# A change to a kernel

A Trainium2 kernel in raw Bass. Each change is traced through the code before it is run; then its result is given, and at the end why.

## The inputs

From the reference program:

~~~python
D_MODEL = 1024
BATCH = 1
SEQ = 256
DEPTH = 1
GRID_W = 64
D_MIX = D_MODEL
EPS = 1e-6
CONV_W = 256
CONV_K = 3
NA_HEADS = 4
NA_DH = 64
NA_W = NA_HEADS * NA_DH
NA_KH = 8
NA_KW = 16
GDN_HEADS = 4
GDN_DK = 128
GDN_DV = 128
GDN_W = GDN_HEADS * GDN_DV
GDN_CONV_K = 3
GDN_CHUNK = 64
GDN_QKV = 2 * GDN_HEADS * GDN_DK + GDN_W
IN_SPLITS = (CONV_W, CONV_W, CONV_W, NA_W, NA_W, NA_W, GDN_QKV, GDN_W, 2 * GDN_HEADS, 2 * GDN_HEADS)
D_IN = 3 * CONV_W + 3 * NA_W + GDN_QKV + GDN_W + 4 * GDN_HEADS
N_GROUPS = 4
EXPERTS_PER_GROUP = 8
N_EXPERTS = N_GROUPS * EXPERTS_PER_GROUP
TOP_K = 2
D_EXPERT = 512
MOE_BLOCK = 256
GLA_HEADS = 4
GLA_DK = 64
GLA_DV = 128
GLA_RANK = 16
GLA_TAU = 16.0
GLA_CHUNK = 64
MOBA_HEADS = 8
MOBA_HD = 64
MOBA_BLOCK = 256
MOBA_TOPK = 3
MOBA_QCHUNK = 64
ROPE_THETA = 10000.0
MIX_WIDTH = GLA_HEADS * GLA_DV + MOBA_HEADS * MOBA_HD
IN_WIDTH = sum(IN_SPLITS_2)
PEER_HEADS = 8
PEER_NKEYS = 128
PEER_N = PEER_NKEYS * PEER_NKEYS
PEER_QDIM = 256
def setup_inputs(seed=0):
    out = dict(first_inputs(seed))
    for name, value in second_inputs(seed + 1).items():
        if name != "x":
            out[name + "_2"] = value
    return out
def setup_inputs(seed=0):
    import zlib
    import numpy as np
    out = dict(_drawn_inputs(seed))
    spreads = {}
    factors = {'norm_mix_w': 4.188,
     'norm_ffn_w': 3.7,
     'na_rpb': 7.917,
     'gdn_a_log': 2.82,
     'gdn_norm_w': 8.0,
     'router_group_b': 8.0,
     'router_expert_b': 28.648,
     'norm1_w_2': 3.247,
     'gla_b_alpha_2': 3.115,
     'gla_out_norm_w_2': 6.069,
     'moba_q_norm_w_2': 8.0,
     'moba_k_norm_w_2': 8.0,
     'mix_scale_2': 16.398,
     'norm2_w_2': 64.0,
     'peer_w_query_2': 3.62,
     'peer_subkeys_2': 3.635,
     'peer_u_2': 4.283,
     'peer_v_2': 3.717}
    for name, (base, spread) in spreads.items():
        noise = np.random.default_rng([zlib.crc32(name.encode()), seed]).standard_normal(out[name].shape)
        drawn = base * np.exp(spread * noise) if base else spread * noise
        out[name] = __import__('jax').numpy.asarray(drawn.astype(out[name].dtype))
    for name, factor in factors.items():
        out[name] = (out[name] * factor).astype(out[name].dtype)
    return out
~~~

## The kernel

This version passes the check below. Parts that the changes do not touch are left out, as marked.

~~~python
from contextlib import ExitStack
import numpy as np
import concourse.bass as bass
from concourse import mybir
F32 = mybir.dt.float32
U32 = mybir.dt.uint32
ALU = mybir.AluOpType
ACT = mybir.ActivationFunctionType
AX = mybir.AxisListType
P = 128
T = 256
TT = T // P
D = 1024
KC = D // P
EPS = 1e-6
NEG = -1e30
N_MOD = 6 * D // 512
CONV_W = 256
NA_H, NA_DH = 4, 64
ROW_W, N_ROWS = 64, T // 64
NA_KW, NA_KH = 16, 8
N_DR, N_DC = 2 * NA_KH - 1, 2 * NA_KW - 1
GH, GD = 4, 128
LEVELS = 7
# ... lines 25 to 30 stand in the diff
S_OPS = 13
CAP = 64
D_EXP = 512
# ... lines 34 to 41 stand in the diff
    a = _off
    _off += n
    return a
# ... lines 45 to 49 left out
C_LVL = _take(2 * LEVELS * P)
C_IOTA = _take(P)
# ... lines 52 to 56 left out
def shape_constants():
    c = np.zeros((P, NCONST), np.float32)
    i = np.arange(P)
    c[:, C_ID:C_ID + P] = np.eye(P)
# ... lines 61 to 81 left out
def window_selector():
# ... lines 83 to 85 left out
    for c in range(ROW_W):
        for k in range(ROW_W):
            if start[c] <= k < start[c] + NA_KW:
                e[k - c + NA_KW - 1, c, k] = 1.0
            else:
                e[N_DC, c, k] = NEG
    return e.reshape(N_DC + 1, ROW_W * ROW_W)
class Count:
    def __init__(self, eng, sem, base=0):
        self.eng, self.sem, self.base, self.n = eng, sem, base, 0
    def at(self, base):
# ... lines 97 to 103 left out
def two_blocks(nc, io):
    ctx = ExitStack()
    with ctx:
        def sb(name, shape, dt=F32):
            return ctx.enter_context(nc.sbuf_tensor(name, shape, dt))
        def sem(name):
            return ctx.enter_context(nc.semaphore(name))
# ... lines 111 to 123 stand in the diff
        def W(at, *shape):
            n = 1
            for s in shape:
                n *= s
            assert at + n <= WORK
            v = work[:, at:at + n]
            if len(shape) == 2:
                v = v.rearrange("p (a b) -> p a b", a=shape[0])
            if len(shape) == 3:
                v = v.rearrange("p (a b c) -> p a b c", a=shape[0], b=shape[1])
            return v
        def half_of(h):
            return slice(64 * (h % 2), 64 * (h % 2) + 64)
        _s = [0]
        def S(n):
            a = _s[0]
            _s[0] += n
            assert _s[0] <= 512
# ... lines 142 to 144 left out
        ab1 = W(9216, 2, D)
        h_tok = W(0, TT, D)
# ... lines 147 to 168 left out
        X = W(GD0 + 1024, TT, 4, P)
# ... lines 170 to 210 left out
        y2 = W(0, TT, D)
# ... lines 212 to 229 left out
        a_ms = W(2048, 2 * TT * AH)
        a_rs = W(2112, 2 * TT * AH)
        qT = hT[:, 0:AH // 2, :]
# ... lines 233 to 264 stand in the diff
        conv_a = S(6)
        conv_g = S(36)
        cT = S(8)
# ... lines 268 to 287 left out
        ps = [ctx.enter_context(nc.psum_tensor(f"ps{i}", [P, 512], F32)) for i in range(8)]
        scratch_bias = nc.dram_tensor("bias_scratch", [NA_H * N_DR, ROW_W * ROW_W], F32).ap()
        landed = [sem(f"landed{i}") for i in range(RING)]
        w_used = sem("w_used")
        pe_done = sem("pe_done")
        evac = sem("evac")
# ... lines 294 to 327 left out
        gd_op = sem("gd_op")
        y_ready = sem("y_ready")
        mix_ready = sem("mix_ready")
# ... lines 331 to 338 stand in the diff
        rt_exp = sem("rt_exp")
        masks_ready = sem("masks_ready")
        flag_ready = sem("flag_ready")
# ... lines 342 to 361 left out
        a_in = sem("a_in")
        a_rt = sem("a_rt")
        a_op = sem("a_op")
# ... lines 365 to 381 stand in the diff
        w_in_v = io["w_in"].rearrange("(k p) n -> p k n", p=P)
        w_ada_v = io["w_ada"].rearrange("(k p) n -> p k n", p=P)
        w_out_v = io["w_out"].rearrange("(k p) n -> p k n", p=P)
# ... lines 385 to 388 left out
        N_HEAD = len(tiles)
        N_MOE = 3 * N_EXP
# ... lines 391 to 393 left out
        w_out2_v = io["w_out_2"].rearrange("(k p) n -> p k n", p=P)
        w_q_v = io["peer_w_query"].rearrange("(k p) n -> p k n", p=P)
        tiles2 = [w_in2_v[:, :, a:a + 512] for a in (1552, 2064, 0, 512, 1024, 2576)]
# ... lines 397 to 407 stand in the diff
            sp.dma_start(cT, io["c"]).then_inc(in_start, 16)
            sp.dma_start(consts[:, :], io["consts"]).then_inc(in_start, 16)
            sp.dma_start(sel_w[0:32, :], io["window"]).then_inc(in_bias0, 16)
            sp.dma_start(rpb[0:N_DC + 1, :], io["na_rpb"]).then_inc(in_bias0, 16)
            sp.dma_start(nw[:, :], io["norm_mix_w"].to_broadcast([P, D])).then_inc(in_nw, 16)
            sp.dma_start(ab1.rearrange("p a d -> p (a d)"), io["b_ada"][:, 0:2 * D].to_broadcast([P, 2 * D]))\
                .then_inc(in_ada, 16)
            for i in range(RING):
                sp.dma_start(slot(i), tiles[i]).then_inc(landed[i], 16)
            sp.dma_start(mod[:, :, :].rearrange("p a d -> p (a d)"), io["b_ada"][:, 2 * D:6 * D].to_broadcast([P, 4 * D]))\
                .then_inc(in_ada, 16)
            sp.dma_start(conv_a, io["conv_a_w"]).then_inc(in_small, 16)
            sp.dma_start(conv_g, io["gdn_conv_w"]).then_inc(in_small, 16)
            sp.dma_start(a_log, io["gdn_a_log"].to_broadcast([P, 8])).then_inc(in_small, 16)
            sp.dma_start(dt_b, io["gdn_dt_bias"].to_broadcast([P, 8])).then_inc(in_small, 16)
            sp.dma_start(tail_w[:, :, 0:16], w_in_v[:, :, 3584:3600]).then_inc(in_tail, 16)
            sp.wait_ge(bias_ready, 1)
            sp.dma_start(scratch_bias, bias_rows[0:NA_H * N_DR, :]).then_inc(bias_out, 16)
            sp.wait_ge(bias_out, 16)
            sp.dma_start(gn_w[:, :], io["gdn_norm_w"].to_broadcast([P, P])).then_inc(in_small, 16)
            for r in range(N_ROWS):
                src = scratch_bias.rearrange("(h a) (c k) -> c h a k", h=NA_H, c=ROW_W)[
                    :, :, NA_KH - 1 - r:NA_KH - 1 - r + N_ROWS, :]
                for h in range(NA_H):
                    dst = na_bias[(r % 2) * ROW_W:(r % 2 + 1) * ROW_W, r // 2, h, :]
                    sp.dma_start(dst.rearrange("p (a k) -> p a k", a=N_ROWS), src[:, h, :, :]).then_inc(bias_in, 16)
            for i in range(RING, len(tiles)):
                sp.wait_ge(w_used, i - RING + 1)
                sp.dma_start(slot(i), tiles[i]).then_inc(landed[i % RING], 16)
            with sp.Fori(0, N_EXP // 2) as i:
                for l in range(6):
                    sp.wait_ge(w_used, i * 6 + (N_HEAD + l - RING + 1))
                    e = i * 2 + l % 2
                    v = (w1_v, w3_v, w2_v)[l // 2]
                    sl = (N_HEAD + l) % RING
                    sp.dma_start(slot(sl, 1024 if l >= 4 else 512), v[e, :, :, :]).then_inc(landed[sl], 16)
            for i in range(len(tiles2)):
# ... lines 445 to 450 stand in the diff
                sp.dma_start(out_v[:, t, :], x[:, t, :]).then_inc(out_done, 16)
            sp.wait_ge(out_done, 32)
        @block.scalar
        def _(act):
            n = [0]
            def o(ins):
                n[0] += 1
                ins.then_inc(act_n, 1)
            def sync():
                act.wait_ge(act_n, n[0])
# ... lines 461 to 472 left out
            o(act.activation(g_t3[:, :], g_t2, ACT.Exp, scale=-1.0))
# ... lines 474 to 478 left out
            act.sem_inc(gab_act, 1)
# ... lines 480 to 482 left out
            act.sem_inc(silu_ready, 1)
            for t in range(TT):
                act.wait_ge(na_sc, t + 1)
                for h in range(NA_H):
                    o(act.activation(na_p[:, h, :], na_p[:, h, :], ACT.Exp, bias=na_nm[:, h:h + 1],
                                     accum_out=na_s[:, h:h + 1]))
                sync()
                act.sem_inc(na_exp, 1)
# ... lines 491 to 493 left out
            act.sem_inc(sq_ready, 1)
# ... lines 495 to 502 left out
            act.sem_inc(gab_act, 1)
            for d in range(2):
                for t in range(TT):
# ... lines 506 to 510 left out
                    act.sem_inc(d_out, 1)
                for lv in range(1, LEVELS):
                    for t in range(TT):
                        jb = GD_JOB + GD_JOBS * d + 10 + 6 * (lv - 1) + t
                        act.wait_ge(pe_done, jb + 1)
                        act.activation(tU[:, t, :, :].rearrange("p a b -> p (a b)"), ps[jb % 8][:, :],
                                       ACT.Copy).then_inc(u_copied, 1)
# ... lines 518 to 521 left out
            act.activation(e4, e4, ACT.Exp).then_inc(rt_exp, 1)
            act.wait_ge(rt_logits, 2)
            act.activation(gt[:, :, 0:1], gt[:, :, 0:1], ACT.Exp).then_inc(rt_exp, 1)
            act.wait_ge(flag_ready, 1)
            many = act.value_load(flag[0:1, 0:1], min_val=0, max_val=1)
            with act.If(many == 0):
                with act.Fori(0, N_EXP // 4) as i:
                    for p in range(2):
                        jb = 2 + 12 * p
                        act.wait_ge(f_done, i * 24 + (jb + 1))
                        act.activation(sil, ps[jb % 8][:, :], ACT.Silu).then_inc(f_act, 1)
            with act.Else():
                with act.Fori(0, N_EXP // 2) as i:
                    for u in range(2):
                        for c in range(2):
                            act.wait_ge(s_done, i * 16 + (8 * u + c + 1))
                            act.activation(sil_d[:, 2 * c:2 * c + 2, :],
                                           ps[c][:, :].rearrange("p (a b) -> p a b", a=2), ACT.Silu).then_inc(s_act, 1)
# ... lines 540 to 543 left out
            for i, (dst, f) in enumerate(((gv, ACT.Copy), (ggate, ACT.Silu))):
                for t in range(TT):
                    jb = B2_JOB + 7 + 2 * i + t
                    act.wait_ge(pe_done, jb + 1)
                    act.activation(dst[:, t, :], ps[jb % 8][:, :], f).then_inc(v_copied, 1)
            act.wait_ge(z_in, 1)
            act.activation(ge, ge, ACT.Exp, scale=-1.0).then_inc(z_act, 1)
# ... lines 551 to 553 left out
            act.activation(ge, gb_, ACT.Exp).then_inc(b_act, 1)
            act.wait_ge(b_in, 2)
            act.activation(ge, gb_, ACT.Exp, scale=-1.0).then_inc(b_act, 1)
            act.wait_ge(b_in, 3)
            act.activation(ge, ge, ACT.Exp).then_inc(b_act, 1)
            for t in range(TT):
                act.wait_ge(a_op, t + 1)
                kw = (t + 1) * P
                for h in range(AH):
                    o(act.activation(sc[:, h, 0:kw], sc[:, h, 0:kw], ACT.Exp, bias=na_nm[:, h:h + 1],
                                     accum_out=na_s[:, h:h + 1]))
                sync()
                act.sem_inc(a_exp, 1)
# ... lines 567 to 589 stand in the diff
            w = [0]
            def bank():
                if j[0] >= 8:
                    pe.wait_ge(evac, j[0] - 7)
                return ps[j[0] % 8]
            def full(ins):
                ins.then_inc(pe_done, 1)
                j[0] += 1
            def emptied():
                pe.wait_ge(evac, j[0])
            def weight_tile():
                i = w[0]
                pe.wait_ge(landed[i % RING], 16 * (i // RING + 1))
                w[0] += 1
                return slot(i)
            def transposes_to_hT():
                for t in range(TT):
                    for g in range(2):
                        b = bank()
                        for c in range(4):
                            k = 4 * g + c
                            last = pe.transpose(b[:, c * P:(c + 1) * P], h_tok[:, t, k * P:(k + 1) * P], ident)
# ... lines 612 to 640 left out
            def used():
                pe.wait_ge(pe_done, j[0])
                pe.sem_inc(w_used, 1)
# ... lines 644 to 673 left out
            pe.wait_ge(pe_done, j[0])
            pe.sem_inc(tail_used, 1)
# ... lines 676 to 809 left out
            pe.wait_ge(pe_done, j[0])
            pe.sem_inc(tail_used, 1)
# ... lines 812 to 821 left out
            with pe.If(many == 0):
# ... lines 823 to 843 left out
                with pe.Fori(0, N_EXP // 4) as i:
                    done.at(i * 24 + 2)
                    for p in range(2):
                        for r in range(2):
                            b = fbank()
                            for u in range(2):
                                wi = N_HEAD + 6 * p + 2 * r + u
                                pe.wait_ge(landed[wi % RING], i * 32 + 16 * (wi // RING + 1))
# ... lines 852 to 858 left out
                            pe.sem_inc(w_used, 2)
# ... lines 860 to 870 left out
                        for n in range(2):
                            b = fbank()
                            for u in range(2):
                                wi = N_HEAD + 6 * p + 4 + u
                                pe.wait_ge(landed[wi % RING], i * 32 + 16 * (wi // RING + 1))
# ... lines 876 to 882 left out
                        pe.sem_inc(w_used, 2)
# ... lines 884 to 890 left out
            with pe.Else():
                with pe.Fori(0, N_EXP // 2) as i:
                    for u in range(2):
                        for r in range(2):
                            wi = N_HEAD + 2 * r + u
                            pe.wait_ge(landed[wi % RING], i * 16 + 16 * (wi // RING + 1))
# ... lines 897 to 905 left out
                        pe.wait_ge(landed[wi % RING], i * 16 + 16 * (wi // RING + 1))
# ... lines 907 to 916 left out
                        if u:
                            pe.wait_ge(s_done, i * 16 + (jb + 1))
                            pe.sem_inc(w_used, 6)
# ... lines 920 to 944 left out
            pe.wait_ge(evac, gr_job)
# ... lines 946 to 963 left out
            def scores(t):
                kw = (t + 1) * P
                for g in range(4):
                    b = bank()
                    h0 = 4 * (g // 2) + g % 2
                    for h in (h0, h0 + 2):
                        at = (h - h0) // 2 * T
# ... lines 971 to 1040 left out
            def queries():
                wt = weight_tile()
                for c in range(2):
                    b = bank()
# ... lines 1045 to 1087 stand in the diff
            pool.dma_start(nw[:, :], io["norm_ffn_w"].to_broadcast([P, D])).then_inc(in_nw2, 16)
            pool.wait_ge(tail_used, 1)
            pool.dma_start(tail_w[:, :, :], io["router_w"].rearrange("(k p) n -> p k n", p=P)).then_inc(in_tail2, 16)
            pool.wait_ge(x1_ready, 1)
            pool.dma_start(rb, io["router_b"].to_broadcast([P, 36])).then_inc(in_route, 16)
            pool.wait_ge(nw_used, 2)
            pool.dma_start(nw[:, :], io["final_norm_w"].to_broadcast([P, D])).then_inc(in_nw2, 16)
            pool.dma_start(mod[:, 0, :], io["norm1_w_2"].to_broadcast([P, D])).then_inc(in_nw3, 16)
# ... lines 1096 to 1100 left out
            pool.dma_start(small[:, 320:448], io["gla_out_norm_w"].to_broadcast([P, P])).then_inc(b2_small, 16)
            pool.dma_start(small[:, 448:512], io["moba_q_norm_w"].to_broadcast([P, AD])).then_inc(b2_small, 16)
            pool.dma_start(mod[:, 3, 0:AD], io["moba_k_norm_w"].to_broadcast([P, AD])).then_inc(b2_small, 16)
            pool.wait_ge(nw_used, 3)
            pool.dma_start(nw[:, :], io["mix_scale"].to_broadcast([P, D])).then_inc(in_nw2, 16)
            pool.wait_ge(nw_used, 4)
# ... lines 1107 to 1134 stand in the diff
            j = [0]
            norms = [0]
            def o(ins):
                n[0] += 1
                ins.then_inc(dve_n, 1)
            def sync():
                if n[0]:
                    dve.wait_ge(dve_n, n[0])
            def post(s):
                sync()
                dve.sem_inc(s, 1)
            def job():
                dve.wait_ge(pe_done, j[0] + 1)
                return ps[j[0] % 8]
            def empty(*_):
                sync()
                j[0] += 1
                dve.sem_inc(evac, 1)
            def bc(ap, shape):
                return ap.to_broadcast(shape)
            def rms_scale(squares=h_tok):
                for t in range(TT):
                    o(dve.tensor_tensor_reduce(out=squares[:, t, :], in0=x[:, t, :], in1=x[:, t, :], scale=1.0 / D,
# ... lines 1158 to 1292 left out
            for c in range(4):
# ... lines 1294 to 1297 left out
                dve.sem_inc(l2_in, 1)
# ... lines 1299 to 1320 left out
            for d in range(2):
                neg = consts[:, (C_NEGF if d == 0 else C_NEGB):(C_NEGF if d == 0 else C_NEGB) + P]
                for t in range(TT):
# ... lines 1324 to 1326 left out
                    dve.sem_inc(d_in, 1)
# ... lines 1328 to 1353 left out
                for lv in range(1, LEVELS):
# ... lines 1355 to 1360 left out
                    for t in range(TT):
# ... lines 1362 to 1365 left out
                        if lv < LEVELS - 1:
                            dve.sem_inc(gd_op, 1)
# ... lines 1368 to 1374 left out
                dve.sem_inc(gd_op, 1)
# ... lines 1376 to 1378 left out
                dve.sem_inc(gd_op, 1)
# ... lines 1380 to 1404 left out
                dve.sem_inc(gd_op, 1)
# ... lines 1406 to 1442 left out
            dve.sem_inc(nw_used, 1)
# ... lines 1444 to 1512 left out
            with dve.If(many == 0):
# ... lines 1514 to 1525 left out
                def fempty():
                    own.wait()
                    dve.sem_inc(f_free, 1)
                def selection(c, q):
# ... lines 1530 to 1536 left out
                    dve.sem_inc(p_ready, 1)
# ... lines 1538 to 1542 left out
                dve.sem_inc(f_free, 8)
# ... lines 1544 to 1549 left out
                with dve.Fori(0, N_EXP // 4) as i:
# ... lines 1551 to 1556 left out
                    for p in range(2):
# ... lines 1558 to 1560 left out
                        dve.sem_inc(f_free, 1)
# ... lines 1562 to 1584 left out
            with dve.Else():
                dve.sem_inc(s_free, 8)
# ... lines 1587 to 1591 left out
                with dve.Fori(0, N_EXP // 2) as i:
                    own.at(i * per)
                    f(dve.tensor_copy(g4[:, :, 0:2], G[:, :, bass.ds(i * 2, 2)]))
                    for u in range(2):
                        for c in range(2):
                            dve.wait_ge(s_act, i * 4 + (2 * u + c + 1))
                            dve.sem_inc(s_free, 1)
                        for c in range(2):
# ... lines 1600 to 1603 left out
                            dve.sem_inc(s_free, 1)
                        for t in range(TT):
                            for n2 in range(2):
# ... lines 1607 to 1612 left out
                                dve.sem_inc(s_free, 1)
# ... lines 1614 to 1620 left out
            dve.sem_inc(moe_done, 1)
# ... lines 1622 to 1626 left out
            def norm_weight(m):
# ... lines 1628 to 1633 left out
                dve.sem_inc(nw_used, 1)
                to_hT()
            norm_weight(16)
            two = lambda b: b[:, :].rearrange("p (a b) -> p a b", a=2)
# ... lines 1638 to 1655 left out
            for m, wn in enumerate((small[:, 448:512], mod[:, 3, 0:AD])):
                half = qk_heads[:, m * TT * AH:(m + 1) * TT * AH, :]
# ... lines 1658 to 1798 left out
            for t in range(TT):
                o(dve.tensor_tensor(hd(y2[:, t, 0:512]), hd(y2[:, t, 0:512]),
                                    bc(small[:, 320:448].unsqueeze(1), [P, 4, P]), ALU.mult))
# ... lines 1802 to 1805 left out
            o(dve.reciprocal(rstd[:, 0:8], rstd[:, 0:8]))
            sync()
            for t in range(TT):
                o(dve.tensor_tensor(hd(y2[:, t, 0:512]), hd(y2[:, t, 0:512]),
                                    bc(rstd[:, 4 * t:4 * t + 4].unsqueeze(2), [P, 4, P]), ALU.mult))
            sync()
            dve.wait_ge(in_nw2, 48)
            for t in range(TT):
                o(dve.tensor_tensor(y2[:, t, :], y2[:, t, :], nw[:, :], ALU.mult))
            post(h_ready)
            dve.sem_inc(nw_used, 1)
            to_hT()
            for nn in range(2):
                for t in range(TT):
                    b = job()
                    o(dve.tensor_tensor(x[:, t, nn * 512:(nn + 1) * 512], x[:, t, nn * 512:(nn + 1) * 512], b[:, :],
                                        ALU.add))
# ... lines 1823 to 1928 stand in the diff
    from concourse.bass_utils import run_bass_kernel_spmd as _run
    f = {k: np.asarray(v) for k, v in inputs.items()}
    rows = lambda a: np.ascontiguousarray(a.reshape(1, -1))
    arrays = {
        "x": f["x"][0],
        "c": np.ascontiguousarray(f["c"].reshape(KC, P).T),
        "consts": shape_constants(),
# ... lines 1936 to 1941 left out
        "conv_a_w": np.ascontiguousarray(f["conv_a_w"][0].reshape(3, 2, P).transpose(2, 1, 0).reshape(P, 6)),
        "gdn_conv_w": np.ascontiguousarray(f["gdn_conv_w"][0].reshape(3, 12, P).transpose(2, 1, 0).reshape(P, 36)),
        "gdn_a_log": rows(f["gdn_a_log"]),
        "gdn_dt_bias": rows(f["gdn_dt_bias"]),
        "gdn_norm_w": f["gdn_norm_w"],
        "na_rpb": np.concatenate([f["na_rpb"][0].reshape(NA_H * N_DR, N_DC).T,
                                  np.ones((1, NA_H * N_DR), np.float32)]),
        "w_out": f["w_out"][0],
        "router_w": np.concatenate([f["router_group_w"][0], f["router_expert_w"][0]], axis=1),
        "router_b": np.concatenate([f["router_group_b"], f["router_expert_b"]], axis=1),
# ... lines 1952 to 1954 left out
        "final_norm_w": rows(f["final_norm_w"]),
# ... lines 1956 to 1958 left out
        "gla_b_alpha": np.ascontiguousarray(f["gla_b_alpha_2"][0].reshape(2, P).T),
# ... lines 1960 to 1962 left out
        "mix_scale": f["mix_scale_2"],
        "w_out_2": f["w_out_2"][0],
# ... lines 1965 to 1972 stand in the diff
    for name, a in arrays.items():
        a = np.ascontiguousarray(a)
        feed[name + "_d"] = a
        io[name] = nc.dram_tensor(name + "_d", a.shape, mybir.dt.from_np(a.dtype), kind="ExternalInput").ap()
    io["out"] = nc.dram_tensor("out_d", (T, D), F32, kind="ExternalOutput").ap()
    two_blocks(nc, io)
    r = _run(nc, [feed], core_ids=[0])
    return r.results[0]["out_d"].reshape(1, T, D)
~~~

## The check

Each version is built for the chip and then run in the instruction-level simulator with its race detector on. The run must end, and the outputs must be finite and agree with the reference within bounds. A version can fail by a data race, a semaphore race, a deadlock, NaN or inf, wrong values, a read of memory that it has not written, or a refusal by the build. The simulator fills memory that was never written with NaN and refuses most reads of bytes that still belong to an earlier tile.

## Change 1, to the kernel above

~~~diff
--- before.py
+++ after.py
@@ -25,6 +25,7 @@
 W_IN_TILES = 7
 N_EXP, N_GRP, EPG = 32, 4, 8
 B2_JOB = 190
+Q_JOB = 247
 GD_JOB = 72
 GD_JOBS = 8 + 2 + 6 * (LEVELS - 2) + 4 + 7
 F_OPS = 2 + 2 * 19
@@ -34,8 +35,16 @@
 LH, LDK, LDV, CH = 4, 64, 128, 64
 AH, AD = 8, 64
 PH, PK, PTOP = 8, 128, 16
-U_RING, V_RING = 8, 16
 RING = 6
+NPAIR = PK // 2
+GTOK = 8
+NGRP = T // GTOK
+HALF_J = PK // 2
+UV_RING = 4
+EXP_AFTER = (30, 41)
+PICKS_AT = 44
+G0_FROM = 45
+G1_FROM = 1
 _off = 0
 def _take(n):
     global _off
@@ -111,13 +120,14 @@
         ring = sb("ring", [P, RING, 4096])
         x = sb("x", [P, TT, D])
         hT = sb("hT", [P, KC, T])
-        mod = sb("mod", [P, 4, D])
-        nw = sb("nw", [P, D])
         consts = sb("consts_sb", [P, NCONST])
         tail_w = sb("tail_w", [P, KC, 36])
         small = sb("small", [P, 512])
         WORK = 15664
-        work = sb("work", [P, WORK])
+        big = sb("big", [P, 5 * D + WORK])
+        mod = big[:, 0:4 * D].rearrange("p (a d) -> p a d", a=4)
+        nw = big[:, 4 * D:5 * D]
+        work = big[:, 5 * D:5 * D + WORK]
         ident = consts[:, C_ID:C_ID + P]
         u_inc = consts[:, C_UINC:C_UINC + P]
         l_inc = consts[:, C_LINC:C_LINC + P]
@@ -233,32 +243,26 @@
         kT = mod[:, 1, :].rearrange("p (b n) -> p b n", n=T)
         sc = W(8192, AH, T)
         pT = W(2048, AH, 2, P)
-        NG = PH // 2
-        qpT = W(2048, 16, T)
-        s_all = W(6144, TT, 16 * PK).rearrange("p t (c k) -> p t c k", k=PK)
-        subT = W(10240, 16, PK)
-        cand = W(12288, 2 * TT, 16, 16)
-        oh = W(13312, 2 * TT, 16, 16)
-        sv = W(14336, 4 * TT, 16)
-        si = W(14464, 4 * TT, 16).bitcast(U32)
-        sif = W(14592, 4 * TT, 16)
-        tv = W(14720, 2 * TT, 16)
-        ti = W(14784, 2 * TT, 16).bitcast(U32)
-        tj = W(14848, 2 * TT, 16).bitcast(U32)
-        tif = W(14912, 2 * TT, 16)
-        tjf = W(14976, 2 * TT, 16)
-        e0 = W(15040, 2 * TT, 16)
-        e1 = W(15104, 2 * TT, 16)
-        gates = W(15168, 2, TT, 32)
-        idx_all = W(15296, 2, TT, 32).bitcast(U32)
-        idx_cur = W(15424, TT, 16).bitcast(U32)
-        dots = W(15456, TT, 16)
-        gel = W(15488, TT, 16)
-        w_cur = W(15520, TT, 16)
-        gsum = W(15552, 2 * TT)
-        junk = W(2048, 2, D)
-        diag = W(4096, 4, P)
-        zeros = W(4608, P)
+        qpT = W(0, 16, T)
+        subT = W(4096, 16, PK)
+        picks = W(4096, TT, 3, P)
+        tj = W(4864, PH, 16).bitcast(U32)
+        tif = W(4992, PH, 16)
+        tjf = W(5120, PH, 16)
+        gsum = W(5248, TT, PH)
+        sv = W(6144, 2 * PH, 16)
+        si = W(6400, 2 * PH, 16).bitcast(U32)
+        sif = W(6656, 2 * PH, 16)
+        tv = W(6912, PH, 16)
+        ti = W(7040, PH, 16).bitcast(U32)
+        s_all = W(7168, TT, 16 * PK).rearrange("p t (c k) -> p t c k", k=PK)
+        cand = W(11264, PH, 16, 16)
+        oh = W(13312, PH, 16, 16)
+        ohi = W(11264, 2 * GTOK, P).rearrange("p (b t) i -> p b t i", b=2)
+        ohj = W(13312, 2 * GTOK, HALF_J).rearrange("p (b t) j -> p b t j", b=2)
+        idxT = consts[:, C_LVL:C_LVL + 3 * T].rearrange("p (c t) -> p c t", c=3)
+        act_half = [ring[:, 0:4, :].rearrange("p a (j t) -> p (a j) t", t=T),
+                    big[:, 0:HALF_J * T].rearrange("p (j t) -> p j t", t=T)]
         mixT = hT
         gn_w = W(9024, P)
         ones = consts[:, C_ONE:C_ONE + P]
@@ -331,8 +335,6 @@
         x1_ready = sem("x1_ready")
         out_done = sem("out_done")
         in_route = sem("in_route")
-        zeros_ready = sem("zeros_ready")
-        gathers = sem("gathers")
         in_nw2 = sem("in_nw2")
         in_tail2 = sem("in_tail2")
         rt_logits = sem("rt_logits")
@@ -365,17 +367,20 @@
         a_exp = sem("a_exp")
         x3_ready = sem("x3_ready")
         in_sub = sem("in_sub")
+        q_copied = sem("q_copied")
         e_in = sem("e_in")
         e_act = sem("e_act")
+        uv_landed = [sem(f"uv_landed{i}") for i in range(UV_RING)]
+        u_done = sem("u_done")
+        v_done = sem("v_done")
+        gelu_done = sem("gelu_done")
+        picks_ready = sem("picks_ready")
         idx_ready = sem("idx_ready")
-        idx_copied = sem("idx_copied")
-        u_landed = [sem(f"u_landed{i}") for i in range(U_RING)]
-        v_landed = [sem(f"v_landed{i}") for i in range(V_RING)]
-        u_free = sem("u_free")
-        v_free = sem("v_free")
-        gelu_done = sem("gelu_done")
-        w_ready = sem("w_ready")
-        diag_ready = sem("diag_ready")
+        ohi_ready = sem("ohi_ready")
+        ohj_raw = sem("ohj_raw")
+        ohj_ready = sem("ohj_ready")
+        g_done = sem("g_done")
+        g_free = sem("g_free")
         p_done = sem("p_done")
         p_taken = sem("p_taken")
         block = ctx.enter_context(nc.Block())
@@ -397,11 +402,10 @@
         tiles2 += [w_out2_v[:, :, n * 512:(n + 1) * 512] for n in range(2)]
         tiles2 += [w_q_v[:, :, n * 512:(n + 1) * 512] for n in range(4)]
         def slot(i, cols=512):
-            return ring[:, i % RING, :].rearrange("p (k n) -> p k n", n=cols)
-        def u_ring(k):
-            return ring[:, 3 + k % U_RING // 4, k % 4 * D:(k % 4 + 1) * D]
-        def v_ring(k):
-            return ring[:, (5 + k // 4) % RING, k % 4 * D:(k % 4 + 1) * D]
+            return ring[:, (i + 1) % RING, :].rearrange("p (k n) -> p k n", n=cols)
+        def uv_slot(i):
+            q = i % UV_RING
+            return ring[:, 4 + q // 2, (q % 2) * 2 * D:(q % 2 + 1) * 2 * D]
         @block.sync
         def _(sp):
             sp.dma_start(x[:, :, :], io["x"].rearrange("(a p) d -> p a d", p=P)).then_inc(in_start, 16)
@@ -445,6 +449,15 @@
                 n2 = N_HEAD + N_MOE + i
                 sp.wait_ge(w_used, n2 - RING + 1)
                 sp.dma_start(slot(n2), tiles2[i]).then_inc(landed[n2 % RING], 16)
+            for i in range(2 * NPAIR):
+                if i < UV_RING:
+                    sp.wait_ge(w_used, N_HEAD + N_MOE + 7 + i // 2)
+                elif i < NPAIR + UV_RING:
+                    sp.wait_ge(u_done, i - UV_RING + 1)
+                else:
+                    sp.wait_ge(v_done, i - NPAIR - UV_RING + 1)
+                src = io["peer_u"][i] if i < NPAIR else io["peer_v"][i - NPAIR]
+                sp.dma_start(uv_slot(i), src).then_inc(uv_landed[i % UV_RING], 16)
             out_v = io["out"].rearrange("(a p) d -> p a d", p=P)
             for t in range(TT):
                 sp.wait_ge(p_taken, t + 1)
@@ -567,23 +580,20 @@
             act.wait_ge(o_in, 1)
             act.activation(rstd[:, 0:8], ms[:, 0:8], ACT.Sqrt).then_inc(rt_ready, 1)
             norm_roots()
-            def exp_gates(g):
-                act.wait_ge(e_in, g + 1)
-                act.activation(gates[:, g % 2, :, :], gates[:, g % 2, :, :], ACT.Exp).then_inc(e_act, 1)
-            exp_gates(0)
-            for n2 in range(NG):
-                for q in range(2):
-                    if q and n2 < NG - 1:
-                        exp_gates(n2 + 1)
-                    for t in range(TT):
-                        step = q * TT + (2 * TT * n2 + t)
-                        act.wait_ge(u_free, step * 16 + (U_RING + 16))
-                        act.activation(gel[:, t, :], dots[:, t, :], ACT.Gelu).then_inc(gelu_done, 1)
-                        act.wait_ge(w_ready, step + 1)
-                        for k in range(16):
-                            act.wait_ge(v_free, step * 16 + (V_RING + k - 3))
-                            act.activation(diag[:, k % 4, :], ident, ACT.Copy,
-                                           scale=w_cur[:, t, k:k + 1]).then_inc(diag_ready, 1)
+            for i in range(8):
+                act.wait_ge(pe_done, Q_JOB + i + 1)
+                act.activation(qpT[:, 2 * i:2 * i + 2, :], ps[(Q_JOB + i) % 8][:, :].rearrange("p (a b) -> p a b", a=2),
+                               ACT.Copy).then_inc(q_copied, 1)
+            def exp_gates(t):
+                act.wait_ge(e_in, t + 1)
+                act.activation(picks[:, t, 2, :], picks[:, t, 2, :], ACT.Exp).then_inc(e_act, 1)
+            for i in range(NPAIR):
+                act.wait_ge(u_done, i + 1)
+                act.activation(act_half[i // 32][:, 2 * (i % 32):2 * (i % 32) + 2, :],
+                               ps[i % 2][:, :].rearrange("p (a b) -> p a b", a=2), ACT.Gelu).then_inc(gelu_done, 1)
+                for t in range(TT):
+                    if i == EXP_AFTER[t]:
+                        exp_gates(t)
         @block.tensor
         def _(pe):
             j = [0]
@@ -1045,43 +1055,75 @@
                     feature_major(b, 0, wt, c * 256, P)
                     full(feature_major(b, T, wt, c * 256 + P, P))
                 used()
-            def key_scores(g, behind):
-                pe.wait_ge(evac, j[0] - behind)
-                for t in range(TT):
+            def key_scores(t):
+                for g in range(4):
                     b = bank()
                     for c in range(4):
                         k = 4 * g + c
                         last = pe.matmul(b[:, c * P:(c + 1) * P], qpT[:, k, t * P:(t + 1) * P], subT[:, k, :],
                                          start=True, stop=True)
                     full(last)
-            queries()
+            assert j[0] == Q_JOB, j[0]
+            for g in range(4):
+                queries()
             pe.wait_ge(in_sub, 16)
-            key_scores(0, 0)
-            for g in range(3):
-                queries()
-            pe.wait_ge(pe_done, j[0])
-            pe.sem_inc(v_free, V_RING)
-            for g in range(1, 4):
-                key_scores(g, 4)
             emptied()
-            pe.wait_ge(zeros_ready, 1)
-            for n in range(2 * TT):
-                pe.matmul(ps[n][:, :], zeros, h_tok[:, 0, 0:512], start=True, stop=False, skip_group_check=True)
-            for n2 in range(NG):
-                with pe.Fori(0, 2) as q:
+            for t in range(TT):
+                key_scores(t)
+            emptied()
+            jobs = [0]
+            def g_bank():
+                if jobs[0] >= 2:
+                    pe.wait_ge(g_free, jobs[0] - 1)
+                jobs[0] += 1
+                return ps[2 + (jobs[0] - 1) % 2]
+            def gate_group(hf, g):
+                n = hf * NGRP + g
+                pe.wait_ge(ohi_ready, n + 1)
+                pe.wait_ge(ohj_ready, n + 1)
+                b = g_bank()
+                for q in range(GTOK):
+                    last = pe.matmul(b[:, q * HALF_J:(q + 1) * HALF_J], ohi[:, n % 2, q, :], ohj[:, n % 2, q, :],
+                                     start=True, stop=True)
+                last.then_inc(g_done, 1)
+            for i in range(NPAIR):
+                pe.wait_ge(uv_landed[i % UV_RING], 16 * (i // UV_RING + 1))
+                if i >= 2:
+                    pe.wait_ge(gelu_done, i - 1)
+                wt = uv_slot(i).rearrange("p (a k n) -> p a k n", a=2, k=KC)
+                for a in range(2):
+                    for k in range(KC):
+                        last = pe.matmul(ps[i % 2][:, a * T:(a + 1) * T], wt[:, a, k, :], hT[:, k, :],
+                                         start=(k == 0), stop=(k == KC - 1))
+                last.then_inc(u_done, 1)
+                if i == PICKS_AT:
                     for t in range(TT):
-                        step = q * TT + (2 * TT * n2 + t)
-                        for k in range(16):
-                            pe.wait_ge(diag_ready, step * 16 + (k + 1))
-                            pe.wait_ge(v_landed[k], step * 16 + 16)
-                            for n in range(2):
-                                last = pe.matmul(ps[2 * t + n][:, :], diag[:, k % 4, :],
-                                                 v_ring(k)[:, n * 512:(n + 1) * 512],
-                                                 start=False, stop=False, skip_group_check=True)
-                            last.then_inc(v_free, 1)
-            for n in range(2 * TT):
-                last = pe.matmul(ps[n][:, :], zeros, h_tok[:, 0, 0:512], start=False, stop=True, skip_group_check=True)
-            last.then_inc(p_done, 1)
+                        pe.wait_ge(picks_ready, t + 1)
+                        b = g_bank()
+                        for c in range(3):
+                            last = pe.transpose(b[:, c * P:(c + 1) * P], picks[:, t, c, :], ident)
+                        last.then_inc(g_done, 1)
+                if G0_FROM <= i < G0_FROM + NGRP // 2:
+                    gate_group(0, 2 * (i - G0_FROM))
+                    gate_group(0, 2 * (i - G0_FROM) + 1)
+            for i in range(NPAIR):
+                n = NPAIR + i
+                pe.wait_ge(uv_landed[n % UV_RING], 16 * (n // UV_RING + 1))
+                if i % 32 == 0:
+                    pe.wait_ge(g_free, 2 + NGRP * (i // 32 + 1))
+                for a in range(2):
+                    jj = 2 * (i % 32) + a
+                    for t in range(TT):
+                        for c in range(2):
+                            last = pe.matmul(ps[4 + 2 * t + c][:, :], act_half[i // 32][:, jj, t * P:(t + 1) * P],
+                                             uv_slot(n)[:, a * D + c * 512:a * D + (c + 1) * 512],
+                                             start=(i == 0 and a == 0), stop=(i == NPAIR - 1 and a == 1))
+                last.then_inc(v_done, 1)
+                if G1_FROM <= i < G1_FROM + NGRP // 2:
+                    gate_group(1, 2 * (i - G1_FROM))
+                    gate_group(1, 2 * (i - G1_FROM) + 1)
+            pe.wait_ge(v_done, NPAIR)
+            pe.sem_inc(p_done, 1)
         @block.gpsimd
         def _(pool):
             pool.wait_ge(nw_used, 1)
@@ -1107,28 +1149,13 @@
             pool.dma_start(mod[:, 0, :], io["norm2_w"].to_broadcast([P, D])).then_inc(in_nw3, 16)
             pool.wait_ge(x3_ready, 1)
             pool.dma_start(subT, io["subkeys"]).then_inc(in_sub, 16)
-            for n2 in range(NG):
-                pool.wait_ge(idx_ready, n2 + 1)
-                with pool.Fori(0, 2) as q:
-                    for t in range(TT):
-                        step = q * TT + (2 * TT * n2 + t)
-                        pool.tensor_copy(idx_cur[:, t, :], idx_all[:, n2 % 2, t, bass.ds(q * 16, 16)])\
-                            .then_inc(idx_copied, 1)
-                        pool.wait_ge(idx_copied, step + 1)
-                        for k in range(16):
-                            pool.wait_ge(u_free, step * 16 + (k + 1))
-                            pool.sem_inc(gathers, 1)
-                            pool.indirect_dma_start(
-                                out=u_ring(k), out_offset=None, in_=io["peer_u"],
-                                in_offset=bass.IndirectOffsetOnAxis(ap=idx_cur[:, t, k:k + 1], axis=0),
-                            ).then_inc(u_landed[k % U_RING], 16)
-                        for k in range(16):
-                            pool.wait_ge(v_free, step * 16 + (k + 1))
-                            pool.sem_inc(gathers, 1)
-                            pool.indirect_dma_start(
-                                out=v_ring(k), out_offset=None, in_=io["peer_v"],
-                                in_offset=bass.IndirectOffsetOnAxis(ap=idx_cur[:, t, k:k + 1], axis=0),
-                            ).then_inc(v_landed[k], 16)
+            pool.wait_ge(idx_ready, TT)
+            for hf in range(2):
+                for g in range(NGRP):
+                    n = hf * NGRP + g
+                    pool.wait_ge(ohj_raw, n + 1)
+                    gate = idxT[:, 2, g * GTOK:(g + 1) * GTOK].unsqueeze(2).to_broadcast([P, GTOK, HALF_J])
+                    pool.tensor_tensor(ohj[:, n % 2, :, :], ohj[:, n % 2, :, :], gate, ALU.mult).then_inc(ohj_ready, 1)
         @block.vector
         def _(dve):
             n = [0]
@@ -1823,106 +1850,109 @@
                     empty()
             post(x3_ready)
             norm_weight(32)
-            def queries_in(g):
-                for c in range(2):
-                    b = job()
-                    o(dve.tensor_copy(qpT[:, 4 * g + 2 * c:4 * g + 2 * c + 2, :], two(b)))
-                    empty()
-            def scores_in(g):
-                for t in range(TT):
+            def best16(rows, val, ind, src):
+                for r in range(rows):
+                    o(dve.max(val(r)[:, 0:8], src(r)))
+                sync()
+                for r in range(rows):
+                    o(dve.max_index(ind(r)[:, 0:8], val(r)[:, 0:8], src(r)))
+                sync()
+                for r in range(rows):
+                    o(dve.match_replace(src(r), val(r)[:, 0:8], src(r), NEG))
+                sync()
+                for r in range(rows):
+                    o(dve.max(val(r)[:, 8:16], src(r)))
+                sync()
+                for r in range(rows):
+                    o(dve.max_index(ind(r)[:, 8:16], val(r)[:, 8:16], src(r)))
+                sync()
+            def route(t):
+                best16(2 * PH, lambda r: sv[:, r, :], lambda r: si[:, r, :], lambda r: s_all[:, t, r, :])
+                o(dve.tensor_copy(sif, si))
+                sv2 = sv.rearrange("p (h c) k -> p h c k", c=2)
+                o(dve.tensor_tensor(cand, bc(sv2[:, :, 0, :].unsqueeze(3), [P, PH, 16, 16]),
+                                    bc(sv2[:, :, 1, :].unsqueeze(2), [P, PH, 16, 16]), ALU.add))
+                sync()
+                best16(PH, lambda r: tv[:, r, :], lambda r: ti[:, r, :],
+                       lambda r: cand[:, r, :, :].rearrange("p a b -> p (a b)"))
+                gate = picks[:, t, 2, :].rearrange("p (h k) -> p h k", h=PH)
+                o(dve.tensor_tensor(gate, tv, bc(tv[:, :, 0:1], [P, PH, 16]), ALU.subtract))
+                post(e_in)
+                o(dve.tensor_scalar(tj, ti, 15, None, ALU.bitwise_and))
+                sync()
+                o(dve.tensor_scalar(ti, ti, 4, None, ALU.logical_shift_right))
+                o(dve.tensor_copy(tjf, tj))
+                sync()
+                o(dve.tensor_copy(tif, ti))
+                sync()
+                io16 = consts[:, C_IOTA:C_IOTA + 16]
+                sif2 = sif.rearrange("p (h c) k -> p h c k", c=2)
+                for c, pos in enumerate((tif, tjf)):
+                    o(dve.tensor_tensor(oh.rearrange("p a b c -> p (a b) c"), bc(io16.unsqueeze(1), [P, PH * 16, 16]),
+                                        bc(pos.rearrange("p a b -> p (a b)").unsqueeze(2), [P, PH * 16, 16]),
+                                        ALU.is_equal))
+                    sync()
+                    o(dve.tensor_tensor(oh, oh, bc(sif2[:, :, c, :].unsqueeze(2), [P, PH, 16, 16]), ALU.mult))
+                    sync()
+                    o(dve.tensor_reduce(picks[:, t, c, :], oh.rearrange("p a b c -> p (a b) c"), AX.X, ALU.add))
+                    sync()
+            def finish_gates(t):
+                gate = picks[:, t, 2, :].rearrange("p (h k) -> p h k", h=PH)
+                dve.wait_ge(e_act, t + 1)
+                o(dve.tensor_reduce(gsum[:, t, :], gate, AX.X, ALU.add))
+                sync()
+                o(dve.reciprocal(gsum[:, t, :], gsum[:, t, :]))
+                sync()
+                o(dve.tensor_tensor(gate, gate, bc(gsum[:, t, :].unsqueeze(2), [P, PH, 16]), ALU.mult))
+                post(picks_ready)
+            for i in range(8):
+                job()
+                dve.wait_ge(q_copied, i + 1)
+                empty()
+            for t in range(TT):
+                for g in range(4):
                     b = job()
                     o(dve.tensor_copy(s_all[:, t, 4 * g:4 * g + 4, :], b4(b)))
                     empty()
-            def best16(rows, val, ind, src):
-                for r in range(rows):
-                    o(dve.max(val(r)[:, 0:8], src(r)))
-                sync()
-                for r in range(rows):
-                    o(dve.max_index(ind(r)[:, 0:8], val(r)[:, 0:8], src(r)))
-                sync()
-                for r in range(rows):
-                    o(dve.match_replace(src(r), val(r)[:, 0:8], src(r), NEG))
-                sync()
-                for r in range(rows):
-                    o(dve.max(val(r)[:, 8:16], src(r)))
-                sync()
-                for r in range(rows):
-                    o(dve.max_index(ind(r)[:, 8:16], val(r)[:, 8:16], src(r)))
-                sync()
-            def route(g):
-                best16(4 * TT, lambda r: sv[:, r, :], lambda r: si[:, r, :],
-                       lambda r: s_all[:, r // 4, 4 * g + r % 4, :])
-                o(dve.tensor_copy(sif, si))
-                for r in range(2 * TT):
-                    o(dve.tensor_tensor(cand[:, r, :, :], bc(sv[:, 2 * r, :].unsqueeze(2), [P, 16, 16]),
-                                        bc(sv[:, 2 * r + 1, :].unsqueeze(1), [P, 16, 16]), ALU.add))
-                sync()
-                best16(2 * TT, lambda r: tv[:, r, :], lambda r: ti[:, r, :],
-                       lambda r: cand[:, r, :, :].rearrange("p a b -> p (a b)"))
-                gv3 = gates[:, g % 2, :, :].rearrange("p t (h k) -> p (t h) k", h=2)
-                o(dve.tensor_tensor(gv3, tv, bc(tv[:, :, 0:1], [P, 2 * TT, 16]), ALU.subtract))
-                post(e_in)
-                o(dve.tensor_scalar(tj, ti, 15, None, ALU.bitwise_and))
-                sync()
-                o(dve.tensor_scalar(ti, ti, 4, None, ALU.logical_shift_right))
-                o(dve.tensor_copy(tjf, tj))
-                sync()
-                o(dve.tensor_copy(tif, ti))
-                sync()
-                io16 = consts[:, C_IOTA:C_IOTA + 16]
-                for half, (pos, dst) in enumerate(((tif, e0), (tjf, e1))):
-                    o(dve.tensor_tensor(oh.rearrange("p a b c -> p (a b) c"), bc(io16.unsqueeze(1), [P, 2 * TT * 16, 16]),
-                                        bc(pos.rearrange("p a b -> p (a b)").unsqueeze(2), [P, 2 * TT * 16, 16]),
-                                        ALU.is_equal))
-                    sync()
-                    for r in range(2 * TT):
-                        o(dve.tensor_tensor(oh[:, r, :, :], oh[:, r, :, :],
-                                            bc(sif[:, 2 * r + half, :].unsqueeze(1), [P, 16, 16]), ALU.mult))
-                    sync()
-                    o(dve.tensor_reduce(dst.rearrange("p a b -> p (a b)"), oh.rearrange("p a b c -> p (a b) c"),
-                                        AX.X, ALU.add))
-                    sync()
-                o(dve.scalar_tensor_tensor(e0, e0, float(PK), e1, ALU.mult, ALU.add))
-                sync()
-                o(dve.tensor_copy(idx_all[:, g % 2, :, :].rearrange("p t k -> p (t k)"), e0.rearrange("p a b -> p (a b)")))
+            for t in range(TT):
+                route(t)
+            for t in range(TT):
+                finish_gates(t)
+            for t in range(TT):
+                dve.wait_ge(g_done, t + 1)
+                o(dve.tensor_copy(idxT[:, :, t * P:(t + 1) * P],
+                                  ps[2 + t][:, 0:3 * P].rearrange("p (c t) -> p c t", c=3)))
                 post(idx_ready)
-                dve.wait_ge(e_act, g + 1)
-                o(dve.tensor_reduce(gsum, gv3, AX.X, ALU.add))
-                sync()
-                o(dve.reciprocal(gsum, gsum))
-                sync()
-                o(dve.tensor_tensor(gv3, gv3, bc(gsum.unsqueeze(2), [P, 2 * TT, 16]), ALU.mult))
-                sync()
-            queries_in(0)
-            scores_in(0)
-            dve.sem_inc(u_free, U_RING)
-            route(0)
-            for g in range(1, 4):
-                queries_in(g)
-            for g in range(1, 4):
-                scores_in(g)
-            o(dve.memset(zeros, 0.0))
-            post(zeros_ready)
-            for n2 in range(NG):
-                for q in range(2):
-                    if q and n2 < NG - 1:
-                        route(n2 + 1)
-                    for t in range(TT):
-                        step = q * TT + (2 * TT * n2 + t)
-                        for k in range(16):
-                            dve.wait_ge(u_landed[k % U_RING], step * 32 + 16 * (k // U_RING + 1))
-                            dve.wait_ge(u_free, step * 16 + (U_RING + k - 1))
-                            dve.tensor_tensor_reduce(out=junk[:, k % 2, :], in0=u_ring(k), in1=h_tok[:, t, :], scale=1.0,
-                                                     scalar=0.0, op0=ALU.mult, op1=ALU.add,
-                                                     accum_out=dots[:, t, k:k + 1]).then_inc(u_free, 1)
-                        dve.wait_ge(gelu_done, step + 1)
-                        dve.tensor_tensor(w_cur[:, t, :], gel[:, t, :],
-                                          gates[:, n2 % 2, t, q * 16:(q + 1) * 16], ALU.mult).then_inc(w_ready, 1)
+                dve.sem_inc(g_free, 1)
+            def gate_rows(hf, g):
+                n = hf * NGRP + g
+                if n >= 2:
+                    dve.wait_ge(g_done, TT + n - 1)
+                cols = slice(g * GTOK, (g + 1) * GTOK)
+                at = C_IOTA + hf * HALF_J
+                dve.tensor_tensor(ohj[:, n % 2, :, :], bc(consts[:, at:at + HALF_J].unsqueeze(1), [P, GTOK, HALF_J]),
+                                  bc(idxT[:, 1, cols].unsqueeze(2), [P, GTOK, HALF_J]), ALU.is_equal)\
+                    .then_inc(ohj_raw, 1)
+                dve.tensor_tensor(ohi[:, n % 2, :, :], bc(consts[:, C_IOTA:C_IOTA + P].unsqueeze(1), [P, GTOK, P]),
+                                  bc(idxT[:, 0, cols].unsqueeze(2), [P, GTOK, P]), ALU.is_equal).then_inc(ohi_ready, 1)
+            def gate_into(hf, g):
+                n = hf * NGRP + g
+                dve.wait_ge(g_done, TT + n + 1)
+                a = act_half[hf][:, :, g * GTOK:(g + 1) * GTOK].rearrange("p j t -> p t j")
+                dve.tensor_tensor(a, a, ps[2 + n % 2][:, :].rearrange("p (t j) -> p t j", t=GTOK),
+                                  ALU.mult).then_inc(g_free, 1)
+            for hf in range(2):
+                gate_rows(hf, 0)
+                dve.wait_ge(gelu_done, NPAIR // 2 * (hf + 1))
+                for g in range(NGRP):
+                    if g + 1 < NGRP:
+                        gate_rows(hf, g + 1)
+                    gate_into(hf, g)
             dve.wait_ge(p_done, 1)
             for t in range(TT):
                 for n2 in range(2):
                     xs = x[:, t, n2 * 512:(n2 + 1) * 512]
-                    o(dve.tensor_tensor(xs, xs, ps[2 * t + n2][:, :], ALU.add))
+                    o(dve.tensor_tensor(xs, xs, ps[4 + 2 * t + n2][:, :], ALU.add))
                 post(p_taken)
 def kernel(**inputs):
     import concourse.bacc as _bacc
@@ -1965,8 +1995,10 @@
         "norm2_w": f["norm2_w_2"],
         "peer_w_query": f["peer_w_query_2"][0],
         "subkeys": np.ascontiguousarray(f["peer_subkeys_2"][0].reshape(16, PK, P).transpose(2, 0, 1)),
-        "peer_u": f["peer_u_2"][0],
-        "peer_v": f["peer_v_2"][0],
+        "peer_u": np.ascontiguousarray(
+            f["peer_u_2"][0].reshape(PK, NPAIR, 2, KC, P).transpose(1, 4, 2, 3, 0).reshape(NPAIR, P, 2 * D)),
+        "peer_v": np.ascontiguousarray(
+            f["peer_v_2"][0].reshape(PK, NPAIR, 2, D).transpose(1, 0, 2, 3).reshape(NPAIR, P, 2 * D)),
     }
     nc = _bacc.Bacc("TRN2", target_bir_lowering=False, num_devices=1)
     io, feed = {}, {}
~~~

### Trace

1. Hunks in order.
 - Constants: Q_JOB=247, NPAIR=64, GTOK=8, NGRP=32, HALF_J=64, UV_RING=4, EXP_AFTER, PICKS_AT, G0_FROM, G1_FROM.
 - `mod`, `nw`, `work` become slices of `big`.
 - New work views; `idxT` on `consts` at C_LVL; `act_half` on `ring` 0-3 and `big[0:16384]`.
 - Semaphores: gather ones out; q_copied, uv_landed, u_done, v_done, picks_ready, ohi_ready, ohj_raw, ohj_ready, g_done, g_free in.
 - `slot` moves by one; `uv_slot` in ring rows 4, 5.
 - SP streams 128 u/v tiles.
 - ACT copies queries to `qpT`, runs 64 Gelus and two Exps.
 - PE: all queries, scores, u loop on ps0/1, transposes and gate groups on ps2/3, v loop on ps4-7.
 - Pool: multiplies gates into `ohj`; gathers go.
 - DVE: route per token tile, one-hots, gate products, final add.
 - Host layouts of peer_u, peer_v.

2. Space. `big` is 5·1024+15664 floats, the sum of the three it replaces. The highest new view is `oh`, 13312+2048=15360, under the 15664 assert. `act_half[1]` ends at 16384 = 5120+11264, so it stops exactly at work 11264, where `ohi` begins. `ohi` ends at 13312 and `ohj` at 14336. `idxT` takes 768 of the 1792 columns of C_LVL, so C_IOTA is untouched.

3. Does the moved slot collide with the uv rows? The old u rows 3, 4 and v start at 5 fit N_HEAD≡3 mod 6, and N_MOE=96≡0. The w_out2 tiles (+6, +7) then sit in new rows 4, 5, and the four w_q tiles in rows 0-3. SP waits `N_HEAD + N_MOE + 7 + i // 2`: uv 0, 1 (row 4) need the first w_out2 tile used, uv 2, 3 (row 5) the second. The counts match row by row. The definition of `tiles` is left out; this residue comes from the old rings.

4. uv reuse. For i=4 the wait is u_done≥1; for i=67 it is u_done≥64, the end of tile 63; for i=68 it is v_done≥1, which ends tile 64 in the same slot; for i=127 it is v_done≥60. A slot's next DMA is issued only after PE consumed the former one, so `16 * (i // UV_RING + 1)` is met by the right transfer only. PE's landing wait precedes each read.

5. Query evacuation. ACT waits `pe_done >= Q_JOB + i + 1`, copies the bank, increments q_copied; DVE waits q_copied i+1 and only then increments evac. PE's `emptied()` before the scores covers all eight copies. `qpT` at 0..4096 covers `h_tok` 0..2048, but the transposes that read h_tok precede the queries on PE and their evacuations are DVE's. Nothing later needs h_tok, since u reads `hT`. The assertion `j[0] == Q_JOB` rests on job counts in lines left out; no printed line contradicts 247.

6. subT moved to 4096..6144, written after x3_ready. h_tok and y2 end at 2048 and pT at 4096, so the printed views of that phase miss it; norm_weight's scratch is in lines left out. `picks` overlaps subT at 4096..4864, but DVE routes only after all eight score jobs, each gated by pe_done, so PE has finished with subT.

7. Does `act_half[1]` overwrite routing data? Gelu i writes big[512(i-32)] onward. i=32..41 covers mod and nw, whose last printed use is norm_weight(32). i=42..49 covers qpT, dead after the scores. i=50 reaches work 4096, the picks. PE meets `if i == PICKS_AT` at 44 and waits picks_ready for both t before u 45, so Gelu 50, which needs u_done≥51, follows both the transposes and every DVE routing operation, whose `post` synchronises dve_n. The s_all area starts at Gelu 56. This closes at the in-order PE queue: the Trainium skill's TensorE page states that matmuls start and complete in program order.

8. `act_half[0]` on rows 0-3: Gelu 0 waits u_done≥1, behind all query matmuls that read w_q. No DMA targets those rows later.

9. Could the Exp waits deadlock? ACT after Gelu 30 waits e_in 1, after Gelu 41 e_in 2. DVE posts e_in from route(0), route(1) without waiting on ACT; finish_gates waits e_act 1 and 2 afterwards. PE needs picks_ready only at i=44, and u 41 was issued by then. No cycle.

10. PSUM ps2/3. Job m waits g_free≥m-1, the release of job m-2: job 2 (gate 0) needs 1, given after idx copy 0; job 4 needs 3, given by gate_into(0,0). DVE waits `TT + n + 1` before reading. Eight starts share a bank on disjoint columns: by the Trainium skill's PSUM page a first matmul clears bits, not data, and no column accumulates here, so earlier tokens survive. In the u bank the a=1 start likewise follows the finished a=0 group. ps4-7 each hold one group, started only at i=0, a=0; `emptied()` freed them first.

11. One-hot buffers. gate_rows n≥2 waits g_done≥TT+n-1=n+1, the end of gate n-2: n=2 needs 3, n=63 needs 64. That covers PE's read and, through ohj_ready, Pool's in-place product. Pool waits idx_ready 2 and ohj_raw n+1; PE waits both ready counts. DVE issues rows g+1 before gate_into(g), so PE always finds two. G0 runs at i=45..60, 32 groups; G1 at v steps 1..16.

12. Gate products against v. DVE waits gelu_done 32, then 64, so no Gelu still writes the half. v 0 waits g_free≥34 and v 32 needs 66, exactly 2+32 and 2+64. p_done follows v_done 64.

13. Arithmetic. peer_u gives (pair, p, a, k, i) with expert i·128+2·pair+a; peer_v gives (pair, i, a, d). u yields [i, t] and v contracts over i with 2(i%32)+a inside each half. G[i,j] sums gates over 128 picks, so repeated experts add as they should. cand position a·16+b agrees with the shift by 4 and mask 15; sif2 c=0 is the first key.

14. Operands. cand add and oh product now use three free dims, such as `sif2[:, :, c, :].unsqueeze(2)`. The skill's DVE operand page gives tensor_tensor three 3-D patterns, and partitions travel apart from them, so three free dims fit. Pool touches SBUF only; each gate product has one PSUM input.

15. Forecast. No fault was found in the printed lines. The riskiest access is Gelu's write over routing scratch in `act_half[1]`, closed by `pe.wait_ge(picks_ready, t + 1)` before u 45. Remaining doubt is the hidden job count and scratch regions. The version is expected to pass.

Verdict before the run: it passes the check (chance of passing: 83 in 100).

### Result

The version passed the check. It also gave the right result on a Trainium2 chip.

## Why change 1 passed

A near version was refused by the build:

~~~text
AssertionError: tensor_tensor on nc.gpsimd: is_equal with in0 dt.float32, in1 dt.float32 and out dt.float32 has no Pool-engine datapath: with a floating-point out the Pool engine runs only pow, or add, subtract and mult on floating-point inputs (neuron-cc: NCC_IBIR766 "the Pool engine only supports pow/add/subtract/mult for float TensorTensor", or NCC_IXCG966 / NCC_IXCG083 when in0 is a 32- or 64-bit integer); use nc.vector.tensor_tensor
  line 2012, in kernel: two_blocks(nc, io)
  line 1126, in two_blocks: @block.gpsimd
  line 1158, in _: pool.tensor_tensor(ohi[:, n % 2, :, :], iota_i.unsqueeze(1).to_broadcast([P, GTOK, P]),
~~~

From that version to this one:

~~~diff
--- before.py
+++ after.py
@@ -378,4 +378,5 @@
         idx_ready = sem("idx_ready")
         ohi_ready = sem("ohi_ready")
+        ohj_raw = sem("ohj_raw")
         ohj_ready = sem("ohj_ready")
         g_done = sem("g_done")
@@ -1149,14 +1150,11 @@
             pool.wait_ge(x3_ready, 1)
             pool.dma_start(subT, io["subkeys"]).then_inc(in_sub, 16)
-            iota_i = consts[:, C_IOTA:C_IOTA + P]
             pool.wait_ge(idx_ready, TT)
             for hf in range(2):
                 for g in range(NGRP):
                     n = hf * NGRP + g
-                    if n >= 2:
-                        pool.wait_ge(g_done, TT + n - 1)
-                    pool.tensor_tensor(ohi[:, n % 2, :, :], iota_i.unsqueeze(1).to_broadcast([P, GTOK, P]),
-                                       idxT[:, 0, g * GTOK:(g + 1) * GTOK].unsqueeze(2).to_broadcast([P, GTOK, P]),
-                                       ALU.is_equal).then_inc(ohi_ready, 1)
+                    pool.wait_ge(ohj_raw, n + 1)
+                    gate = idxT[:, 2, g * GTOK:(g + 1) * GTOK].unsqueeze(2).to_broadcast([P, GTOK, HALF_J])
+                    pool.tensor_tensor(ohj[:, n % 2, :, :], ohj[:, n % 2, :, :], gate, ALU.mult).then_inc(ohj_ready, 1)
         @block.vector
         def _(dve):
@@ -1933,9 +1931,9 @@
                 cols = slice(g * GTOK, (g + 1) * GTOK)
                 at = C_IOTA + hf * HALF_J
-                o(dve.tensor_tensor(ohj[:, n % 2, :, :], bc(consts[:, at:at + HALF_J].unsqueeze(1), [P, GTOK, HALF_J]),
-                                    bc(idxT[:, 1, cols].unsqueeze(2), [P, GTOK, HALF_J]), ALU.is_equal))
-                sync()
-                dve.tensor_tensor(ohj[:, n % 2, :, :], ohj[:, n % 2, :, :],
-                                  bc(idxT[:, 2, cols].unsqueeze(2), [P, GTOK, HALF_J]), ALU.mult).then_inc(ohj_ready, 1)
+                dve.tensor_tensor(ohj[:, n % 2, :, :], bc(consts[:, at:at + HALF_J].unsqueeze(1), [P, GTOK, HALF_J]),
+                                  bc(idxT[:, 1, cols].unsqueeze(2), [P, GTOK, HALF_J]), ALU.is_equal)\
+                    .then_inc(ohj_raw, 1)
+                dve.tensor_tensor(ohi[:, n % 2, :, :], bc(consts[:, C_IOTA:C_IOTA + P].unsqueeze(1), [P, GTOK, P]),
+                                  bc(idxT[:, 0, cols].unsqueeze(2), [P, GTOK, P]), ALU.is_equal).then_inc(ohi_ready, 1)
             def gate_into(hf, g):
                 n = hf * NGRP + g
~~~

The one-hot rows must be built and gated on engines that can run the operation. The near version gave Pool `pool.tensor_tensor(ohi[:, n % 2, :, :], ... ALU.is_equal)` with float inputs and a float out. The message states the deciding rule: with a floating-point out, Pool runs only pow, or add, subtract and mult on floating-point inputs. This version puts both `is_equal` compares on `dve.tensor_tensor` and gives Pool `ohj[:, n % 2, :, :], gate, ALU.mult`, an F32 multiply in SBUF, which that rule allows.

The exchange adds a hand-over. DVE's compare ends in `.then_inc(ohj_raw, 1)`, Pool waits `ohj_raw, n + 1`, and PE waits `ohj_ready, n + 1`. Pool no longer waits g_done itself; DVE's `dve.wait_ge(g_done, TT + n - 1)` stands before the compare that raises ohj_raw, so Pool's write into a reused half also follows gate n-2. DVE's write of `ohi` stands behind the same wait, so both double-buffered tiles are covered.

The other place that could easily break is the Gelu output in `big`, which runs over the routing scratch from i=50. `pe.wait_ge(picks_ready, t + 1)` at `PICKS_AT`=44 holds u 45 and later back until both tiles are routed.

The trace in hindsight. The forecast was right. Step 14 came nearest to the place where the near version broke, but checked "Pool touches SBUF only", the pattern dimensions and the PSUM inputs; it never asked whether Pool can run the operation, which the message makes the deciding point. Step 11 closed the hand-over correctly: n=2 needs g_done 3, n=63 needs 64, and Pool inherits that through ohj_raw. Step 7's counts hold: 4096+5120=9216=18·512, hence i=50; s_all at 12288=24·512, hence i=56. One clause of step 11 is too strong, "so PE always finds two": `if g + 1 < NGRP` issues no rows ahead of the last gate_into of a half; PE then only waits on ohi_ready and ohj_ready, so its conclusion stands. Steps 3, 5 and 6 rested on left-out lines (tile list, job count, norm_weight's scratch); the pass settles them for the simulator, and the chip run gave the right result.

To carry over. When a `tensor_tensor` moves to the Pool engine, check the operation together with its in and out dtypes, as with a floating-point out a float compare is refused where a float multiply is allowed; then check that the wait protecting the reused buffer still reaches Pool's write through the new semaphore.
